# A change to a kernel

A Trainium2 kernel in raw Bass. Each change is traced through the code before it is run; then its result is given, and at the end why.

## The inputs

From the reference program:

~~~python
D_MODEL = 1024
BATCH = 1
SEQ = 256
DEPTH = 1
D_FF = 2816
RMS_EPS = 1e-6
N_DIR = 2
D_HYENA = 512
HYENA_ORDER = 2
HYENA_BANDS = 16
HYENA_EMB = 2 * HYENA_BANDS + 1
HYENA_FFN = 64
HYENA_MIN_DECAY = abs(math.log(1e-2)) / 1.5
HYENA_MAX_DECAY = abs(math.log(1e-2)) / 0.3
FILTER_EPS = 1e-6
D_RWKV = 512
RWKV_HEAD = 64
RWKV_HEADS = D_RWKV // RWKV_HEAD
DECAY_LORA = 64
AAA_LORA = 64
GATE_LORA = 160
GN_EPS = 64e-5
N_HY_IN = 3 * D_HYENA
N_RW_IN = 3 * D_RWKV + N_DIR * (DECAY_LORA + AAA_LORA) + GATE_LORA
N_GATE = 2 * D_MODEL
N_IN = N_HY_IN + N_RW_IN + N_GATE
MEM_LEN = 256
SB_HEADS = 16
SB_HEAD_DIM = 64
SB_WIDTH = SB_HEADS * SB_HEAD_DIM
SB_BLOCK = 128
SSM_EXPAND = 2
SSM_INNER = SSM_EXPAND * D_MODEL
SSM_HEAD_DIM = 64
SSM_HEADS = SSM_INNER // SSM_HEAD_DIM
SSM_GROUPS = 4
SSM_STATE = 128
SSM_CONV = 4
SSM_CHUNK = 128
SSM_CONV_DIM = SSM_INNER + 2 * SSM_GROUPS * SSM_STATE
XA_HEADS = 4
XA_HEAD_DIM = D_MODEL // XA_HEADS
_drawn_inputs = setup_inputs
def setup_inputs(seed=0):
    out = dict(first_inputs(seed))
    for name, value in second_inputs(seed + 1).items():
        if name != "x":
            out[name + "_2"] = value
    return out
def setup_inputs(seed=0):
    import zlib
    import numpy as np
    out = dict(_drawn_inputs(seed))
    spreads = {}
    factors = {'rw_w2': 2.896,
     'rw_k_k': 4.417,
     'rw_k_a': 2.758,
     'rw_ln_w': 3.828,
     'rw_ln_b': 8.0,
     'conv_b_2': 6.218,
     'g_ssm_norm_2': 4.191,
     'g_post_mix_2': 3.531,
     'g_pre_xa_2': 4.541,
     'g_mem_2': 3.031,
     'g_post_xa_2': 11.116,
     'g_pre_ffn_2': 10.798,
     'g_post_ffn_2': 22.275}
    for name, (base, spread) in spreads.items():
        noise = np.random.default_rng([zlib.crc32(name.encode()), seed]).standard_normal(out[name].shape)
        drawn = base * np.exp(spread * noise) if base else spread * noise
        out[name] = __import__('jax').numpy.asarray(drawn.astype(out[name].dtype))
    for name, factor in factors.items():
        out[name] = (out[name] * factor).astype(out[name].dtype)
    return out
~~~

## The kernel

This version passes the check below. Parts that the changes do not touch are left out, as marked.

~~~python
import math
from contextlib import ExitStack
import numpy as np
import concourse.bass as bass
from concourse import mybir
F32 = mybir.dt.float32
F32R = mybir.dt.float32r
ALU = mybir.AluOpType
ACT = mybir.ActivationFunctionType
AX = mybir.AxisListType
P = 128
T = 256
TB = T // P
D = 1024
KD = D // P
# ... lines 16 to 22 left out
CH = 32
# ... lines 24 to 26 left out
RING = 4
# ... lines 28 to 68 left out
PARAMS = {}
_n = 0
for _name, _cols in [
    ("ffn1_norm", KD), ("mix_norm", KD), ("ffn2_norm", KD), ("final_norm", KD), ("g_pre_mix", KD),
# ... lines 73 to 77 left out
]:
    PARAMS[_name] = (_n, _cols)
    _n += _cols
NPARAMS = _n
TABLES = {}
_n = 0
for _name, _cols in [
    ("ident", P), ("ones", P), ("head_ones", P), ("upper", 2 * P), ("level_n", P), ("level_t", 5 * P),
# ... lines 86 to 92 left out
def tables():
# ... lines 94 to 96 left out
    t["ones"] = np.ones((P, P))
# ... lines 98 to 107 left out
    before = (i[:, None] < i[None]).astype(float)
    t["causal"] = np.concatenate([before, np.ones((P, P)), before], 1)
# ... lines 110 to 125 left out
    tt = pos / np.float32(T - 1)
# ... lines 127 to 134 left out
    for name, (at, cols) in TABLES.items():
        out[:, at:at + cols] = t[name]
# ... lines 137 to 139 left out
        self.index, self.engine, self.order = {}, [], []
# ... lines 141 to 250 left out
def build_program(nc, w, params_in, tables_in, x_in, mem_in, lora_in, filt_in, decay_in, out):
    jobs = plan_jobs()
    counts = {}
    with ExitStack() as ctx:
        sems = {}
        def S(name):
            if name not in sems:
                sems[name] = ctx.enter_context(nc.semaphore(name))
                counts[name] = 0
            return sems[name]
# ... lines 261 to 274 left out
        ctx.enter_context(nc.sbuf_tensor("below_split", [P, words - base_words - split_words], F32))
        act_parts = ctx.enter_context(nc.sbuf_tensor("act_parts", [P, 2 * KF * T], F32R))
        h_parts = ctx.enter_context(nc.sbuf_tensor("h_parts", [P, 2 * KD * T], F32R))
        ring_parts = ctx.enter_context(nc.sbuf_tensor("ring_parts", [P, 2 * RING * KD * P], F32R))
        ACT_HI, ACT_LO = (act_parts[:, i * KF * T:(i + 1) * KF * T].rearrange("p (a b) -> p a b", a=KF) for i in range(2))
        H_HI, H_LO = (h_parts[:, i * KD * T:(i + 1) * KD * T].rearrange("p (a b) -> p a b", a=KD) for i in range(2))
        W_HI, W_LO = (ring_parts[:, i * RING * KD * P:(i + 1) * RING * KD * P]
                      .rearrange("p (a b c) -> p a b c", a=RING, b=KD) for i in range(2))
        top = [0]
        def cut(cols, *shape):
            if top[0] < base_words:
                assert top[0] + cols <= base_words
                a = base[:, top[0]:top[0] + cols]
            else:
                a = stages[:, top[0] - base_words:top[0] - base_words + cols]
            top[0] += cols
            assert top[0] <= words, top[0]
            if len(shape) == 2:
                a = a.rearrange("p (a b) -> p a b", a=shape[0], b=shape[1])
            if len(shape) == 3:
                a = a.rearrange("p (a b c) -> p a b c", a=shape[0], b=shape[1], c=shape[2])
            if len(shape) == 4:
                a = a.rearrange("p (a b c d) -> p a b c d", a=shape[0], b=shape[1], c=shape[2], d=shape[3])
            return a
        par = cut(NPARAMS)
        tab_split = TABLES["dft"][0]
        tab = cut(tab_split)
        x = cut(KD * T, KD, T)
        h = cut(KD * T, KD, T)
        ring = cut(RING * KD * P, RING, KD, P)
        root = cut(T)
        rs = cut(T)
        lora = cut(4 * HY, 4, HY)
        gate_tmp = cut(2 * T, 2, T)
        rs2 = gate_tmp[:, 0]
        c_mid = cut(28)
        c_fb = cut(2)
        c_ka = cut(4)
        c_a = cut(1)
        eps = cut(1)
        one_col = cut(1)
        gain_sq = cut(KD)
        assert base_words - top[0] in (0, 1)
        top[0] = free_from = base_words
        act_raw = cut(KF * T, KF, T)[:, 0:2]
        sq = cut(KD * T, KD, T)
        sq2 = sq.rearrange("p (a b) c -> p a (b c)", a=4)
        x2 = x.rearrange("p (a b) c -> p a (b c)", a=4)
        def param(name, i=0, rows=P):
            at, cols = PARAMS[name]
            assert i < cols
            return par[0:rows, at + i:at + i + 1]
        def table(name, rows=P):
            at, cols = TABLES[name]
            return tab[0:rows, at:at + cols]
        ident, ones, head_ones = table("ident"), table("ones"), table("head_ones")
        upper = table("upper").rearrange("p (a b) -> p a b", a=2)
        level_t = table("level_t").rearrange("p (a b) -> p a b", a=5)
        gates_dram = nc.dram_tensor("gates_dram", (P, 8, 2 * T), F32, kind="Internal").ap()
        psum = ctx.enter_context(nc.psum_tensor("psum", [P, 8, 512], F32))
        LP = [psum[:, i, :] for i in range(2)]
        MB = [psum[:, 2 + i, :] for i in range(BANKS)]
# ... lines 337 to 343 stand in the diff
        G = cut(KH * T, KH, T)
        KK = cut(KH * T, KH, T)
        BON = cut(KH * T, KH, T)
        Y = cut(KH * T, KH, T)
        rwkv_from = top[0]
        L = cut(KH * T, KH, T)
        A = cut(KH * T, KH, T)
        AR = cut(2 * KH * T, KH, TB, 2, P)
        BE = cut(KH * T, KH, T)
        KA = cut(KH * T, KH, T)
        hat_from = top[0]
        BH = cut(KH * T, KH, T)
        KHAT = cut(KH * T, KH, T)
        hat_to = top[0]
        TM = {n: cut(TB * HY, TB, HY) for n in ("v", "alpha", "beta", "kappa")}
        BX = cut(4 * 4 * 2 * P, 4, 4, 2, P)
        KX = cut(4 * 4 * 2 * P, 4, 4, 2, P)
        WT = cut(KH * T, KH, T)
        AV = cut(TB * HY, TB, HY)
        EEND = cut(KH * NCH)
        tr_from = top[0]
        RV = cut(KH * T, KH, T)
        C = BE
        EP, EX, EN = C, KA, BH
        top[0] = tr_from
        TN = cut(4 * HY, 4, 4, P)
        TT = cut(4 * HY, 4, 4, P)
        rwkv_top = top[0]
        top[0] = hat_from
        BT = cut(2 * HY, 2, 4, P)
        PR = cut(2 * HY, 2, 4, P)
        assert top[0] <= hat_to
        top[0] = tr_from
        HS = cut((NCH + 1) * KH * 64, NCH + 1, KH * 64)
        SA = cut(TB * HY, TB, 2, HY // 2)
        assert top[0] <= rwkv_top
        top[0] = rwkv_from
        FK = cut(2 * NFREQ * HY, ORDERS, NFREQ, HY)
        FKP = cut(2 * HY, ORDERS, HY)
        sin_in = cut(T)
        sin_k = cut(T)
        sin_out = cut(2 * T, 2, T)
        assert top[0] == hat_from
        late_tab = cut(TB * 2 * T + NFREQ * T + T)
        dft = late_tab[:, 0:TB * 2 * T].rearrange("p (a b) -> p a b", a=TB)
        idft = late_tab[:, TB * 2 * T:TB * 2 * T + NFREQ * T].rearrange("p (a b) -> p a b", a=NFREQ)
        feats = late_tab[:, TB * 2 * T + NFREQ * T:]
        filt_w = cut(2 * 64 + 4 * HY)
        spectra_from = top[0]
        fsum = cut(2 * 2 * HY, ORDERS, TB, HY)
        fdiff = cut(2 * 2 * HY, ORDERS, TB, HY)
        fnorm = cut(2 * HY, ORDERS, HY)
        env_from = top[0]
        env = cut(4 * 2 * HY, TB, 4, HY)
        decay_row = cut(4 * HY, 4, HY)
        top[0] = env_from
        ZF = cut(4 * HY, 4, HY)
        Z1, Z2 = BON, KK
        top[0] = spectra_from
        ZT = cut(TB * HY, TB, HY)
        YF = cut(NFREQ * HY, NFREQ, HY)
# ... lines 405 to 452 left out
        def tell(ins, name, n=1):
            ins.then_inc(S(name), n)
            counts[name] += n
            return counts[name]
# ... lines 457 to 477 left out
        def over(a, n):
            return a.unsqueeze(1).broadcast_to([a.shape[0], n, a.shape[1]])
        def along(a, n):
            return a.unsqueeze(2).broadcast_to([a.shape[0], a.shape[1], n])
        NORMS = ["ffn1_norm", "mix_norm", "ffn2_norm", "final_norm", "g_pre_mix", "g_mem", "g_post_mix",
                 "g_pre_xa", "g_post_xa", "g_pre_ffn", "g_post_ffn"]
        X_VERSION = {"mix_norm": 1, "ffn2_norm": 2, "final_norm": 3, "g_pre_mix": 4, "g_pre_xa": 5, "g_pre_ffn": 6}
# ... lines 485 to 500 left out
        def split_tiles(eng, make, first, end):
            loops = (end - first) // RING
            if loops > 1:
                with eng.Fori(0, loops) as it:
                    for i in range(RING):
                        make(eng, first + i, it)
            else:
                loops = 0
            for n in range(first + RING * loops, end):
                make(eng, n)
        block = ctx.enter_context(nc.Block())
        @block.sync
        def _(sp):
            w_tile = [w[n] for n in range(RING)]
            for s in range(RING):
                sp.dma_start(ring[:, s].rearrange("p a b -> p (a b)"), w_tile[s]).then_inc(landed[s], 16)
            def refill(m, split, it=None):
                slot = m % RING
                if split:
                    value = SPLIT_RANK[m] + 1
                    sp.wait_ge(S("low_ready"), value if it is None else RING * it + value)
                else:
                    sp.wait_ge(S("tile_used"), m + 1 if it is None else RING * it + (m + 1))
                n = m + RING
                sp.dma_start(flat(ring[:, slot]), w[n] if it is None else w[RING * it + n]).then_inc(landed[slot], 16)
            for first, end, split in RUNS:
                end = min(end, TILES - RING)
                loops = (end - first) // RING
                if loops > 1:
                    with sp.Fori(0, loops) as it:
                        for i in range(RING):
                            refill(first + i, split, it)
                else:
                    loops = 0
                for m in range(first + RING * loops, end):
                    refill(m, split)
        @block.tensor
        def _(pe):
            begun = [0]
            accs = [0]
            blocks_split = [0]
            def mm(o, l, r, start=True, stop=True, loose=False):
                return pe.matmul(o, l, r, start=start, stop=stop, skip_group_check=loose)
            def begin(name):
                i = jobs.index[name]
                assert i == begun[0], (name, i, begun)
                begun[0] += 1
                if i >= BANKS:
                    wait_emptied(pe, jobs.order[i - BANKS][0])
                return MB[i % BANKS]
            def banks_idle():
                for name, engine, _ in reversed(jobs.order[:begun[0]][-BANKS:]):
                    wait_emptied(pe, name)
                if accs[0]:
                    pe.wait_ge(S("acc_read"), accs[0])
            def done(ins):
                tell(ins, "job_done")
            def wait_tile(n, it=None):
                value = 16 * (n // RING + 1)
                pe.wait_ge(landed[n % RING], value if it is None else 16 * it + value)
                return ring[:, n % RING]
            def norm_sum(i):
# ... lines 563 to 573 stand in the diff
                return mm(o, l_lo, r_hi, start=False, stop=stop, loose=loose)
            def wait_parts(n, it=None):
                value = SPLIT_RANK[n] + 1
                pe.wait_ge(S("low_ready"), value if it is None else RING * it + value)
                return W_HI[:, n % RING], W_LO[:, n % RING]
            def pair(name, j, rhs, it=None, parts_of=None, parts=(H_HI, H_LO)):
                g = FIRST_PAIR[name] + j
                if g >= 2:
                    engine, before = PAIR_OWNER[g - 2]
                    pe.wait_ge(S(engine + "_freed_pair"), before + 1 if it is None else before + 1 + 2 * it)
                for half in range(2):
                    if 2 * j + half >= COUNT[name]:
                        break
                    n = START[name] + 2 * j + half
                    dst = LP[g % 2][:, half * T:half * T + T]
                    if name in SPLIT:
                        hi, lo = wait_parts(n, it)
                        for k in range(KD):
                            if parts_of is not None and half == 0:
                                pe.wait_ge(S("h_low"), KD * parts_of + k + 1)
                            m = mm3(dst, hi[:, k], lo[:, k], parts[0][:, k], parts[1][:, k], k == 0, k == KD - 1)
                    else:
                        tile = wait_tile(n, it)
                        for k in range(KD):
                            m = mm(dst, tile[:, k], rhs[:, k], start=k == 0, stop=k == KD - 1)
                    m.then_inc(S("tile_used"), 1)
            def ups(name, rhs, version):
                if name not in SPLIT:
                    pe.wait_ge(S("h_ready"), KD * version)
                pairs = PAIRS[name]
                for j in range(min(2, pairs)):
                    pair(name, j, rhs, None, SPLIT_VERSION[version] if name in SPLIT and j == 0 else None)
                loops = (pairs - 2) // 2
                if COUNT[name] % 2:
                    loops = 0
                if loops > 1:
                    with pe.Fori(0, loops) as it:
                        pair(name, 2, rhs, it)
                        pair(name, 3, rhs, it)
                else:
                    loops = 0
                for j in range(2 + 2 * loops, pairs):
                    pair(name, j, rhs)
            def acc_tile(n, rhs, first, last, it=None):
                tile = wait_tile(n, it)
                for m_ in range(KD):
                    m = mm(ACC[m_ // 2][:, (m_ % 2) * T:(m_ % 2) * T + T], tile[:, m_], rhs,
                           start=first and m_ % 2 == 0, stop=last, loose=True)
                m.then_inc(S("tile_used"), 1)
            def downs(name, rhs):
                banks_idle()
                if name in SPLIT:
                    for k in range(COUNT[name]):
                        hi, lo = wait_parts(START[name] + k)
                        slot = blocks_split[0] % KD
                        blocks_split[0] += 1
                        pe.wait_ge(S("block_low"), blocks_split[0])
                        for m_ in range(KD):
                            m = mm3(ACC[m_ // 2][:, (m_ % 2) * T:(m_ % 2) * T + T], hi[:, m_], lo[:, m_],
                                    H_HI[:, slot], H_LO[:, slot], k == 0 and m_ % 2 == 0,
                                    k == COUNT[name] - 1, loose=True)
                        m.then_inc(S("tile_used"), 1)
# ... lines 636 to 640 left out
            def ffn_down(name, index):
                banks_idle()
                n0 = START[name]
                def one(k, it=None):
# ... lines 645 to 647 left out
                    at = k if it is None else RING * it + k
                    for m_ in range(KD):
                        m = mm3(ACC[m_ // 2][:, (m_ % 2) * T:(m_ % 2) * T + T], hi[:, m_], lo[:, m_],
                                ACT_HI[:, at], ACT_LO[:, at], it is None and k == 0 and m_ % 2 == 0,
                                it is None and k == KF - 1, loose=True)
# ... lines 653 to 661 left out
            def by_token(name, src, parts=(H_HI, H_LO), after_tile=None):
                banks_idle()
                for k in range(COUNT[name]):
# ... lines 665 to 668 left out
                    for b in range(TB):
                        at = slice(b * P, b * P + P)
                        for half in range(2):
                            cols = slice(half * HY, half * HY + HY)
                            if name in SPLIT:
                                m = mm3(ACC[2 * b + half], parts[0][:, k, at], parts[1][:, k, at], hi[:, cols], lo[:, cols],
                                        k == 0, k == COUNT[name] - 1, loose=True)
                            else:
                                m = mm(ACC[2 * b + half], src[:, k, at], tile[:, cols],
                                       start=k == 0, stop=k == COUNT[name] - 1, loose=True)
# ... lines 679 to 689 left out
            def fill(what, limit):
# ... lines 691 to 711 left out
                for k in range(4 * (i % 2), 4 * (i % 2) + 4):
                    m = mm(bank[:, half * T:half * T + T], tile[:, k], h[:, k], start=k == 0, stop=k == KD - 1, loose=True)
# ... lines 714 to 748 left out
            for d in range(2):
# ... lines 750 to 825 left out
                for c in range(NCH):
                    b, r = c // 4, slice(CH * (c % 4), CH * (c % 4) + CH)
                    if c % 4 == 0:
# ... lines 829 to 832 left out
                        for e in range(2):
                            for q in range(KH):
                                hd = 2 * q + e
                                u, hh = 2 * b + hd // 4, hd % 4
                                m = mm(o2[e][:, q * 64:q * 64 + 64], TT[:, u, hh], AV[:, b, hd * 64:hd * 64 + 64],
                                       start=q == 0, stop=c == 0, loose=True)
                    if c:
                        fill("hyena", 12 * d + 4 * (1 + c // 3))
                        pe.wait_ge(S("state_ready"), 7 * d + c)
                        for e in range(2):
                            er = slice(64 * e, 64 * e + 64)
                            for q in range(KH):
                                m = mm(o2[e][r, q * 64:q * 64 + 64], WT[er, q, c * CH:c * CH + CH],
                                       HS[er, c, q * 64:q * 64 + 64], start=False, stop=True, loose=True)
# ... lines 847 to 852 left out
                    for hd in range(8):
                        q, e = hd // 2, slice(64 * (hd % 2), 64 * (hd % 2) + 64)
                        mm(LP[c % 2][e, q * 64:q * 64 + 64], TM["kappa"][r, b, hd * 64:hd * 64 + 64],
                           TM["v"][r, b, hd * 64:hd * 64 + 64], start=hd < 2, stop=False, loose=True)
                    fill("hyena", 12 * d + 4 * (1 + c // 3))
                    pe.wait_ge(S("sa_ready"), 8 * d + c + 1)
                    for hd in range(8):
                        q, e = hd // 2, slice(64 * (hd % 2), 64 * (hd % 2) + 64)
                        m = mm(LP[c % 2][e, q * 64:q * 64 + 64], TM["beta"][r, b, hd * 64:hd * 64 + 64],
                               SA[r, b, hd % 2, q * 64:q * 64 + 64], start=False, stop=True, loose=True)
# ... lines 863 to 866 left out
                for pr in range(2):
                    o = begin(("y", d, pr))
                    for qq in range(2):
                        q = 2 * pr + qq
                        for e in range(2):
                            er = slice(64 * e, 64 * e + 64)
                            hd = 2 * q + e
                            for b in range(TB):
                                u, hh = 2 * b + hd // 4, hd % 4
                                cols = slice(qq * T + b * P, qq * T + b * P + P)
                                mm(o[er, cols], SA[:, b, e, q * 64:q * 64 + 64], BX[:, u, hh, 1],
                                   start=qq == 0 and b == 0, stop=False, loose=True)
                                m = mm(o[er, cols], TM["v"][:, b, hd * 64:hd * 64 + 64], KX[:, u, hh, 1],
                                       start=False, stop=True, loose=True)
                                for cc in range(4):
                                    if 4 * b + cc == 0:
                                        continue
                                    at = qq * T + b * P + cc * CH
                                    m = mm(o[er, at:at + CH], HS[er, 4 * b + cc, q * 64:q * 64 + 64],
                                           AR[er, q, b, 1, cc * CH:cc * CH + CH], start=False, stop=True, loose=True)
# ... lines 887 to 917 left out
            for o_ in range(ORDERS):
                pe.wait_ge(S("filt_sq"), 4 * (o_ + 1))
                o = begin(("filter_norm", o_))
                for i in range(4):
                    m = mm(o, ones, ZSQ[:, o_, i], start=i == 0, stop=i == 3)
# ... lines 923 to 976 left out
            def scores_into(o, i, start, stop):
                q, r = i // 2, slice(64 * (i % 2), 64 * (i % 2) + 64)
                mm(o[:, 0:T], K2[r, q, 0:P], Q[r, q, :], start=start, stop=stop, loose=True)
                return mm(o[:, T:T + P], K2[r, q, P:T], Q[r, q, P:T], start=False, stop=stop, loose=True)
            for n in range(8 + 2):
# ... lines 982 to 985 left out
                for hd in (2 * n - 2, 2 * n - 1):
                    if 1 <= n < 9:
# ... lines 988 to 991 left out
                        mm(o[:, 0:T], table("tri"), lm[:, 0:T], start=False, stop=False, loose=True)
                        mm(o[:, P:T], ones, lm[:, T:T + P], start=False, stop=True, loose=True)
                        done(mm(o[:, T:T + P], table("tri"), lm[:, T:T + P], start=False, stop=True, loose=True))
                if n >= 2:
                    q = n - 2
                    o = begin(("attend", q))
                    for e in range(2):
# ... lines 999 to 1002 left out
                        mm(o[r, 0:T], V2[:, 0, hd * 64:hd * 64 + 64], wa[:, 0:T], start=True, stop=False, loose=True)
                        m = mm(o[r, P:T], V2[:, 1, hd * 64:hd * 64 + 64], wa[:, T:T + P], start=False, stop=True, loose=True)
# ... lines 1005 to 1016 left out
            for g0 in range(0, 4, 2):
                o = begin(("cb", g0))
                for gg in range(2):
                    for b in range(TB):
                        at = (gg * TB + b) * P
                        m = mm(o[:, at:at + P], XBC[:, 16 + g0 + gg, b * P:b * P + P], XBC[:, 20 + g0 + gg, b * P:b * P + P])
# ... lines 1023 to 1034 left out
            def decay_rows(t):
                g, b, half = TURN[t]
                o = begin(("decay_rows", t))
                for i in range(4):
                    hd = 8 * g + 4 * half + i
                    m = mm(o[:, i * P:i * P + P], ident[0:32, hd:hd + 1].broadcast_to([32, P]),
                           dtf[0:32, 2, b * P:b * P + P])
                done(m)
            def ssm_y(t):
# ... lines 1044 to 1049 left out
                for i in range(4):
                    hd = 8 * g + 4 * half + i
                    dst = o[64 * (i % 2):64 * (i % 2) + 64, (i // 2) * P:(i // 2) * P + P]
                    m = mm(dst, XTM[:, b, hd * 64:hd * 64 + 64], DM[:, t % 2, i],
                           start=i < 2, stop=b == 0, loose=True)
                    if b:
                        m = mm(dst, S0[:, g, (4 * half + i) * 64:(4 * half + i) * 64 + 64], CE[:, t % 2, i],
                               start=False, stop=True, loose=True)
# ... lines 1058 to 1067 left out
            for g0 in range(0, 4, 2):
                o = begin(("group_norm", g0))
                for gg in range(2):
                    pe.wait_ge(S("gy_sq"), g0 + gg + 1)
                    for q in range(4):
                        m = mm(o[:, gg * T:gg * T + T], ones, SQ4[:, 4 * (g0 + gg) + q], start=q == 0, stop=q == 3)
# ... lines 1074 to 1120 left out
        def _(a):
            def f(o, i, func, **kw):
                return a.activation(o, i, func, **kw)
            def root_of(i):
# ... lines 1125 to 1127 left out
                tell(f(root, SS, ACT.Sqrt, scale=1.0 / D, bias=eps[:, 0:1]), "root_ready")
# ... lines 1129 to 1160 left out
            def silus(name, version):
                n0, fp = START[name], FIRST_PAIR[name]
                before = PAIR_OWNER[fp][1]
                def one(j, it=None):
# ... lines 1165 to 1170 left out
                    f(gate_tmp[:, j % 2], LP[(fp + j) % 2][:, 0:T], ACT.Silu).then_inc(S("silu_ready"), 1)
# ... lines 1172 to 1196 left out
            a.dma_start(par, params_in).then_inc(S("in_par"), 16)
# ... lines 1198 to 1208 left out
            def taps_mid(p, it):
                bank = LP[(FIRST_PAIR["conv_in"] + p) % 2]
                at = PARAMS["tap_bias"][0]
                for half in range(2):
                    blk = 4 * it + (2 * p + half)
                    ins = f(U[:, blk], bank[:, half * T:half * T + T], ACT.Identity, scale=c_mid[:, bass.ds(blk, 1)],
                            bias=par[:, bass.ds(blk + at, 1)])
# ... lines 1216 to 1346 left out
            a.wait_ge(S("second_sum"), 1)
            tell(f(root, rs2, ACT.Sqrt, bias=eps[:, 0:1]), "root_ready")
            split_h(4)
            def conv_last(p, it):
                bank = LP[(FIRST_PAIR["xbc"] + p) % 2]
                at, bt = PARAMS["conv_w"][0] + 72, PARAMS["conv_b"][0]
                for half in range(2):
                    blk = 4 * it + (2 * p + half)
                    ins = f(XBC[:, blk], bank[:, half * T:half * T + T], ACT.Identity,
                            scale=par[:, bass.ds(blk + at, 1)], bias=par[:, bass.ds(blk + bt, 1)])
# ... lines 1357 to 1359 left out
            for at, scale in ((0, 0.125), (4, 1.0)):
                with a.Fori(0, 2) as it:
                    for p in range(2):
                        ahead("qk", at + p, it)
                        a.wait_ge(S("tile_used"), START["qk"] + 2 * (at + p) + 2 + 4 * it)
                        f(G2[:, 2 * it + (at + p)], LP[(FIRST_PAIR["qk"] + p) % 2], ACT.Copy, scale=scale)\
# ... lines 1366 to 1371 left out
            def z_silu(p, it):
                bank = LP[(FIRST_PAIR["z"] + p) % 2]
# ... lines 1374 to 1416 left out
            for t in range(TURNS):
                if t + 1 < TURNS:
                    exps(t + 1)
                if t % 2:
                    j = t // 2
                    a.wait_ge(S("tile_used"), START["gates2"] + 2 * j + 2)
                    f(G2[:, j], LP[(FIRST_PAIR["gates2"] + j) % 2], ACT.Sigmoid).then_inc(S("act_freed_pair"), 1)
# ... lines 1424 to 1439 left out
            def mem_keys(name, j, to):
                a.wait_ge(S("tile_used"), START[name] + 2 * j + 2)
                f(KM2[:, to], LP[(FIRST_PAIR[name] + j) % 2], ACT.Copy).then_inc(S("act_freed_pair"), 1)
# ... lines 1443 to 1466 left out
            def xa_queries(p, it):
                bank = LP[(FIRST_PAIR["xq"] + p) % 2]
# ... lines 1469 to 1497 left out
        def _(v):
            def tt(o, i, j, op):
                return v.tensor_tensor(o, i, j, op)
# ... lines 1501 to 1505 left out
            def step(ins):
                link(v, ins, "dve_step")
# ... lines 1508 to 1532 left out
                    if split and k >= 2:
                        low_of_h(k - 2)
                if split:
                    low_of_h(KD - 2)
                    low_of_h(KD - 1)
            def residual(name, scale):
                v.wait_ge(S("tile_used"), tiles_done(name))
                for c in range(4):
                    tell(stt(x2[:, c], ACC[c], scale, x2[:, c], MUL, ADD), "x_ready")
                v.wait_ge(S("x_ready"), counts["x_ready"])
                signal("acc_read")
            def post_norm(i):
                inverse_root(i)
                for c in range(4):
                    for k in (2 * c, 2 * c + 1):
                        ins = stt(h[:, k], ACC[c][:, (k % 2) * T:(k % 2) * T + T], param(NORMS[i], k), rs, MUL, MUL)
                        if k < KD - 1:
                            step(ins)
                    if c == 3:
                        tell(ins, "acc_read")
                        v.wait_ge(S("acc_read"), counts["acc_read"])
                    tell(tt(x2[:, c], x2[:, c], flat(h[:, 2 * c:2 * c + 2]), ADD), "x_ready")
            def ffn_mul(name, index):
                n0, fp = START[name], FIRST_PAIR[name]
                def low_of_act(j, it=None):
                    value = KF * index + j + 1
                    v.wait_ge(S("act_high"), value if it is None else value + 2 * it)
                    at = j if it is None else 2 * it + j
                    tt(ACT_LO[:, at], act_raw[:, j % 2], ACT_HI[:, at].bitcast(F32), SUB).then_inc(S("act_low"), 1)
                def one(j, it=None):
                    for n in (n0 + 2 * j + 2, n0 + 2 * j + 3):
                        make_low(v, n, it)
                    value = KF * index + j + 1
                    v.wait_ge(S("silu_ready"), value if it is None else value + 2 * it)
                    if j >= 2:
                        v.wait_ge(S("act_low"), value - 2 if it is None else value - 2 + 2 * it)
                    tt(act_raw[:, j % 2], gate_tmp[:, j % 2], LP[(fp + j) % 2][:, T:2 * T], MUL)\
                        .then_inc(S("dve_freed_pair"), 1)
                    if it is not None or j:
                        low_of_act(j - 1, it)
                one(0)
                one(1)
                with v.Fori(0, (KF - 2) // 2) as it:
                    one(2, it)
                    one(3, it)
                low_of_act(KF - 1)
                down = n0 + 2 * KF
                split_tiles(v, make_low, down + 2, down + KF + (0 if name == "ffn3_up" else 2))
                counts["dve_freed_pair"] += KF
            def ahead(name, j, it=None):
                for n in (START[name] + 2 * j + 2, START[name] + 2 * j + 3):
                    make_low(v, n, it)
            tell(v.memset(eps, EPS), "consts")
            tell(v.memset(one_col, 1.0), "consts")
            v.wait_ge(S("in_par"), 32)
            at_p, at_m, at_n = (PARAMS[n][0] for n in ("tap_prev", "tap_mid", "tap_next"))
            step(ts(c_mid[:, 0:16], par[:, at_p:at_p + 16], -1.0, MUL, 1.0, ADD))
            step(tt(c_mid[:, 0:16], c_mid[:, 0:16], par[:, at_n:at_n + 16], SUB))
            tell(v.tensor_copy(c_mid[:, 16:28], par[:, at_m + 16:at_m + 28]), "coefs")
            step(ts(c_ka, par[:, PARAMS["k_a"][0]:PARAMS["k_a"][0] + 4], -1.0, MUL, 1.0, ADD))
            step(ts(c_fb[0:64], par[0:64, PARAMS["sin_b"][0]:PARAMS["sin_b"][0] + 2], param("sin_f", 0, 64), MUL))
            v.wait_ge(S("coefs"), 1)
# ... lines 1595 to 1603 stand in the diff
            residual("ffn1_down", 0.5)
            norm(1, h, x, "h_ready", None, True)
            def taps(p, it):
                bank = LP[(FIRST_PAIR["conv_in"] + p) % 2]
                v.wait_ge(S("mid_ready"), 2 * it + (p + 1))
                for half in range(2):
                    blk = 4 * it + (2 * p + half)
                    src = bank[:, half * T:half * T + T]
                    stt(U[:, blk, 1:T], src[:, 0:T - 1], par[:, bass.ds(blk + at_p, 1)], U[:, blk, 1:T], MUL, ADD)\
                        .then_inc(S("tap_step"), 1)
                v.wait_ge(S("tap_step"), 4 * it + (2 * p + 2))
                for half in range(2):
                    blk = 4 * it + (2 * p + half)
                    src = bank[:, half * T:half * T + T]
                    ins = stt(U[:, blk, 0:T - 1], src[:, 1:T], par[:, bass.ds(blk + at_n, 1)], U[:, blk, 0:T - 1], MUL, ADD)
                ins.then_inc(S("dve_freed_pair"), 1)
            with v.Fori(0, 3) as it:
                for p in range(2):
                    ahead("conv_in", p, it)
                    taps(p, it)
            ahead("conv_in", 6)
            taps(0, 3)
            taps(1, 3)
            counts["dve_freed_pair"] += 8
            v.wait_ge(S("dve_freed_pair"), counts["dve_freed_pair"])
            for q in range(KH):
                ins = ts(KK[:, q], U[:, 4 + q], param("k_k", q), MUL)
            tell(ins, "kk_raw")
            for half in range(2):
                o = wait_filled(v, ("key_norm", half))
                emptied(ts(flat(BON[:, 2 * half:2 * half + 2]), o, 1e-24, MAX), ("key_norm", half))
            v.wait_ge(S("kk_root"), 1)
            step(v.reciprocal(flat(BON), flat(BON)))
            step(tt(flat(KK), flat(KK), flat(BON), MUL))
            v.wait_ge(S("in_tab"), 16)
            def prepare(d, i):
                def R(s):
                    return s[:, :, ::-1] if d else s
                if i == 0:
                    wait_emptied(v, ("rate_lora", d, 1))
                    tell(v.tensor_tensor_scan(flat(C), table("keep32"), flat(L), 0.0, MUL, ADD), "cum_ready")
                    v.wait_ge(S("cum_ready"), 2 * d + 1)
                elif i == 1:
                    tell(tt(flat(EX), flat(C), flat(L), SUB), "cum_ready")
                    v.wait_ge(S("cum_ready"), 2 * d + 2)
                elif i == 2:
                    for q in range(KH):
                        ins = ts(L[:, q], A[:, q], param("k_a", q), MUL, c_ka[:, q:q + 1], ADD)
                    step(ins)
                elif i == 3:
                    step(tt(L, L, R(U[:, 4:8]), MUL))
                else:
                    step(tt(A, A, R(KK), MUL))
            def hyena_taps(r):
                v.wait_ge(S("hyena_mid"), r + 1)
                for half in range(2):
                    blk, src = 16 + 2 * r + half, GB[:, half * T:half * T + T]
                    ins = stt(U[:, blk, 1:T], src[:, 0:T - 1], param("tap_prev", blk), U[:, blk, 1:T], MUL, ADD)
                step(ins)
                for half in range(2):
                    blk, src = 16 + 2 * r + half, GB[:, half * T:half * T + T]
                    ins = stt(U[:, blk, 0:T - 1], src[:, 1:T], param("tap_next", blk), U[:, blk, 0:T - 1], MUL, ADD)
# ... lines 1666 to 1669 left out
            for d in range(2):
# ... lines 1671 to 1712 left out
                for c in range(NCH):
# ... lines 1714 to 1733 left out
                    st = LP[c % 2][:, 0:KH * 64].rearrange("p (a b) -> p a b", a=KH)
                    if c:
                        fr = HS[:, c].rearrange("p (a b) -> p a b", a=KH)
                        step(tt(to, fr, ends[:, :, c:c + 1].broadcast_to([P, KH, 64]), MUL))
# ... lines 1738 to 1806 left out
                    emptied(tt(FK[:, o_, m_], o, fnorm[:, o_], MUL), ("filter_dft", o_, m_))
                wait_emptied(v, ("filter_dft", o_, 3))
                step(v.tensor_copy(FKP[:, o_], FK[:, o_, 0]))
                step(v.memset(FK[0:1, o_, 2], 0.0))
                o = wait_filled(v, ("nyquist", o_))
                emptied(tt(FKP[0:1, o_], o[0:1], fnorm[0:1, o_], MUL), ("nyquist", o_))
            wait_emptied(v, ("nyquist", 1))
            for o_ in range(ORDERS):
                for pr in range(2):
                    re, im = FK[:, o_, pr], FK[:, o_, 2 + pr]
                    re_im = FKP[:, o_] if pr == 0 else re
                    o = wait_filled(v, ("dft", o_, pr))
                    tt(ZF[:, 0], o, re, MUL)
                    emptied(tt(ZF[:, 1], o, im, MUL), ("dft", o_, pr))
                    o = wait_filled(v, ("dft", o_, 2 + pr))
                    tt(ZF[:, 2], o, im, MUL)
                    emptied(tt(ZF[:, 3], o, re_im, MUL), ("dft", o_, 2 + pr))
                    wait_emptied(v, ("dft", o_, 2 + pr))
                    tt(YF[:, pr], ZF[:, 0], ZF[:, 2], SUB)
                    tell(tt(YF[:, 2 + pr], ZF[:, 1], ZF[:, 3], ADD), "spectrum_ready")
                    v.wait_ge(S("spectrum_ready"), counts["spectrum_ready"])
                if o_:
                    make_low(v, START["rw_out"])
                    make_low(v, START["rw_out"] + 1)
                    for k in range(KH):
                        low_of_block(Y, k)
                zin, dst, xg = (U[:, 24:28], Z1, U[:, 16:20]) if o_ == 0 else (Z1, Z2, U[:, 20:24])
                for half in range(2):
                    o = wait_filled(v, ("idft", o_, half))
                    for qq in range(2):
                        q = 2 * half + qq
                        step(stt(dst[:, q], zin[:, q], param("hy_d", 4 * o_ + q), o[:, qq * T:qq * T + T], MUL, ADD))
                    s2 = slice(2 * half, 2 * half + 2)
                    emptied(tt(flat(dst[:, s2]), flat(dst[:, s2]), flat(xg[:, s2]), MUL), ("idft", o_, half))
                    wait_emptied(v, ("idft", o_, half))
            m12 = M1.rearrange("p (a b) c -> p a (b c)", a=4)
            def gated(name, gate, prev, sem, free=True):
                v.wait_ge(S("tile_used"), tiles_done(name))
                for c in range(4):
                    ins = tt(gate[:, c], ACC[c], gate[:, c], MUL)
                tell(ins, "acc_read")
                v.wait_ge(S("acc_read"), counts["acc_read"])
                if prev is not None:
                    dst, other = prev
                    for c in range(4):
                        ins = tt(dst[:, c], gate[:, c], other[:, c], ADD)
                    tell(ins, sem)
            n0 = START["rw_out"]
            split_tiles(v, make_low, n0 + 2, n0 + 4)
            for k in range(KH):
                low_of_block(Z2, k)
            make_low(v, n0 + 4)
            v.wait_ge(S("gate_in"), 16)
            gated("rw_out", GATE2[:, 4:8], None, None)
            split_tiles(v, make_low, n0 + 5, n0 + 10)
            gated("hy_out", GATE2[:, 0:4], (m12, GATE2[:, 4:8]), "merged")
            for k in range(KD):
                low_of_block(M1, k)
                make_low(v, START["w_out"] + k + 2)
            residual("w_out", 1.0)
            norm(2, h, x, "h_ready", None, True)
            ffn_mul("ffn2_up", 1)
# ... lines 1869 to 1876 stand in the diff
            v.wait_ge(S("x_ready"), counts["x_ready"])
            norm(4, h, x, "h_ready", None, True)
            at_w = PARAMS["conv_w"][0]
            def taps4(p, it):
                bank = LP[(FIRST_PAIR["xbc"] + p) % 2]
                v.wait_ge(S("mid2_ready"), 2 * it + (p + 1))
                for s in (1, 2, 3):
                    if s > 1:
                        v.wait_ge(S("tap4_step"), 4 * it + (2 * p + s - 1))
                    for half in range(2):
                        blk = 4 * it + (2 * p + half)
                        src = bank[:, half * T:half * T + T]
                        ins = stt(XBC[:, blk, s:T], src[:, 0:T - s], par[:, bass.ds(blk + (at_w + 24 * (3 - s)), 1)],
                                  XBC[:, blk, s:T], MUL, ADD)
                    ins.then_inc(S("tap4_step") if s < 3 else S("dve_freed_pair"), 1)
            with v.Fori(0, 6) as it:
                for p in range(2):
                    ahead("xbc", p, it)
                    taps4(p, it)
            counts["dve_freed_pair"] += 12
            make_low(v, START["dt"] + 2)
            v.wait_ge(S("tile_used"), tiles_done("dt"))
            bank = LP[FIRST_PAIR["dt"] % 2]
            r = slice(0, 32)
            tell(ts(dtf[r, 0], bank[r, 0:T], param("dt_bias", 0, 32), ADD), "dve_freed_pair")
            split_tiles(v, make_low, START["qk"] + 2, START["z"] + 2)
            v.wait_ge(S("tile_used"), tiles_done("v"))
            for b in range(TB):
                for half in range(2):
                    ins = v.tensor_copy(V2[:, b, half * HY:half * HY + HY], ACC[2 * b + half])
            tell(ins, "acc_read")
            split_tiles(v, make_low, START["z"] + 2, START["z"] + COUNT["z"])
            v.wait_ge(S("dve_freed_pair"), counts["dve_freed_pair"])
            tell(stt(dtf[r, 1], dtf[r, 0], -1.0, dtf[r, 0], MUL, MIN), "dt_neg")
            for n in range(8 + 2):
                if n == 1:
                    v.wait_ge(S("dt_log"), 1)
                    step(stt(dtf[r, 0], dtf[r, 0], 0.0, dtf[r, 1], MAX, ADD))
                    step(ts(dtf[r, 3], dtf[r, 0], c_a[r, 0:1], MUL))
                    step(v.memset(dtf[r, 5], 1.0))
                    step(v.memset(dtf[r, 5, 0:T:P], 0.0))
                    step(v.tensor_tensor_scan(dtf[r, 2], dtf[r, 5], dtf[r, 3], 0.0, MUL, ADD))
                    tell(ts(dtf[r, 4, 0:P], dtf[r, 2, 0:P], -1.0, MUL, dtf[r, 2, P - 1:P], ADD), "dte_arg")
                if n < 8:
                    for hd in (2 * n, 2 * n + 1):
                        o = wait_filled(v, ("scores", hd))
                        if hd >= 4:
                            v.wait_ge(S("log_ready"), hd - 3)
                        step(ts(SP[:, hd % 4], o[:, 0:3 * P], 0.0, MAX))
                        tell(stt(NEG[:, hd % 4], SP[:, hd % 4], -2.0, o[:, 0:3 * P], MUL, ADD), "neg_abs")
                    for hd in (2 * n, 2 * n + 1):
                        v.wait_ge(S("neg_log"), hd + 1)
                        emptied(tt(SP[:, hd % 4], SP[:, hd % 4], NEG[:, hd % 4], ADD), ("scores", hd))
                if n >= 2:
                    o = wait_filled(v, ("attend", n - 2))
                    emptied(v.tensor_copy(OT[:, n - 2], o[:, 0:T]), ("attend", n - 2))
            for g0 in range(0, 4, 2):
                o = wait_filled(v, ("cb", g0))
                emptied(tt(CBT[:, g0:g0 + 2].rearrange("p a b c -> p (a b) c"), four(o), over(table("until"), 4), MUL),
                        ("cb", g0))
            wait_emptied(v, ("small_turns",))
# ... lines 1938 to 2047 left out
        def _(g_):
# ... lines 2049 to 2055 left out
            for d in range(2):
                g_.wait_ge(S("dir_ready"), d + 1)
                ends = EEND.unsqueeze(2).broadcast_to([P, KH * NCH, CH])
# ... lines 2059 to 2096 left out
def weight_stream(i):
# ... lines 2098 to 2110 left out
    at = np.cumsum([0, D, D, D, 2 * D, 3 * D, 32, D, D])
    q, k, v, z, xbc, dt, ga, gs = (w2[:, at[n]:at[n + 1]] for n in range(8))
# ... lines 2113 to 2130 left out
def parameters(i):
# ... lines 2132 to 2139 left out
    p = {n: cols(i[n]) for n in ("ffn1_norm", "mix_norm", "ffn2_norm", "final_norm")}
# ... lines 2141 to 2151 left out
    for name, (_, n) in PARAMS.items():
        assert p[name].shape == (P, n), (name, p[name].shape)
    return np.concatenate([p[name] for name in PARAMS], 1)
# ... lines 2155 to 2180 left out
~~~

## The check

Each version is built for the chip and then run in the instruction-level simulator with its race detector on. The run must end, and the outputs must be finite and agree with the reference within bounds. A version can fail by a data race, a semaphore race, a deadlock, NaN or inf, wrong values, a read of memory that it has not written, or a refusal by the build. The simulator fills memory that was never written with NaN and refuses most reads of bytes that still belong to an earlier tile.

## Change 1, to the kernel above

~~~diff
--- before.py
+++ after.py
@@ -337,7 +337,7 @@
         ACC = [psum[:, 2 + i, :] for i in range(4)]
         GB = psum[:, 7, :]
         GATE_BANK = [GB, LP[0], LP[1], GB, LP[0], LP[1], GB, LP[0]]
-        SS2 = psum[:, 7, T:2 * T]
+        SS2 = LP[0][:, 0:T]
         SS = psum[:, 7, 0:T]
         top[0] = free_from
         U = cut(28 * T, 28, T)
@@ -563,11 +563,12 @@
                 for c in range(4):
                     pe.wait_ge(S("sq_ready"), 4 * sums_before(i) + c + 1)
                     for k in (2 * c, 2 * c + 1):
-                        m = mm(SS, ones, sq[:, k], start=k == 0, stop=k == KD - 1, loose=i == 3)
-                        if i == 3:
-                            m = mm(SS2, gain_sq[:, k:k + 1].broadcast_to([P, P]), sq[:, k], start=False,
-                                   stop=k == KD - 1, loose=True)
+                        m = mm(SS, ones, sq[:, k], start=k == 0, stop=k == KD - 1)
                 tell(m, "ssq_done")
+                if i == 3:
+                    for k in range(KD):
+                        m = mm(SS2, gain_sq[:, k:k + 1].broadcast_to([P, P]), sq[:, k], start=k == 0, stop=k == KD - 1)
+                    tell(m, "second_psum")
             def mm3(o, l_hi, l_lo, r_hi, r_lo, start, stop, loose=False):
                 mm(o, l_hi, r_hi, start=start, stop=False, loose=loose)
                 mm(o, l_hi, r_lo, start=False, stop=False, loose=loose)
@@ -1595,9 +1596,9 @@
             signal("coefs")
             for c in range(4):
                 v.wait_ge(S(f"in_x{c}"), 16)
-            step(tt(gain_sq, par[:, PARAMS["final_norm"][0]:PARAMS["final_norm"][0] + KD],
-                    par[:, PARAMS["final_norm"][0]:PARAMS["final_norm"][0] + KD], MUL))
             norm(0, h, x, "h_ready", START["ffn1_up"], True)
+            at = PARAMS["final_norm"][0]
+            step(tt(gain_sq, par[:, at:at + KD], par[:, at:at + KD], MUL))
             v.wait_ge(S("c_a_exp"), 1)
             step(ts(c_a[0:32], c_a[0:32], -1.0, MUL))
             ffn_mul("ffn1_up", 0)
@@ -1869,8 +1870,10 @@
             residual("ffn2_down", 0.5)
             inverse_root(3)
             step(stt(rs2, rs, 1.0 / D, rs, MUL, MUL))
-            tell(tt(rs2, rs2, SS2, MUL), "second_sum")
             for k in range(KD):
+                if k == 4:
+                    v.wait_ge(S("second_psum"), 1)
+                    tell(tt(rs2, rs2, SS2, MUL), "second_sum")
                 ins = stt(x[:, k], x[:, k], param(NORMS[3], k), rs, MUL, MUL)
                 if k % 2:
                     tell(ins, "x_ready")
~~~

### Trace

1. Inventory.
- Hunk 1: `SS2` moves from `psum[:, 7, T:2 * T]` (bank 7) to `LP[0][:, 0:T]` (bank 0, columns 0 to 255). `SS` stays in bank 7.
- Hunk 2: in `norm_sum`, the SS chain becomes plain for every i. After `tell(m, "ssq_done")`, i == 3 runs a second chain of 8 matmuls into `SS2`, then `tell(m, "second_psum")`.
- Hunk 3: the DVE write of `gain_sq` moves from before to after `norm(0, ...)`, with a new local `at`.
- Hunk 4: the DVE product `rs2 * SS2` moves from before the x loop to k == 4 inside it, behind `v.wait_ge(S("second_psum"), 1)`.

2. Bank arithmetic. `LP` is banks 0 and 1, and `MB` and `ACC` start at bank 2. `LP[0][:, 0:T]` is 256 fp32, or 1 KiB of a 2 KiB bank, and N=256 fits one matmul. The first SS2 matmul has `start=k == 0`, so k=0 clears the written bits of all of bank 0 and k=1..7 add; the stop comes at k=7. The other half of bank 0 must hold no live partial sum. Its last content is a finished `ffn2_up` pair, since every pair matmul chain ends with stop at k == KD - 1. Whether that content is still wanted is the next question.

3. Are all readers of bank 0 from `ffn2_up` finished before the SS2 chain begins? The readers are ACT's Silu of `LP[(fp + j) % 2][:, 0:T]` and DVE's multiply of columns T:2T. With KF = 2816/128 = 22, pairs j=20 and j=21 are the last users of the two LP banks. DVE waits `silu_ready` for j before its multiply, so the Silu reader precedes the DVE reader. `low_of_act(21)` waits `act_high`, which the GpSimd split of `act_raw` gives after the multiply. Then DVE reaches `residual("ffn2_down", 0.5)`, behind `tile_used` for the whole down projection, and posts `x_ready`. The norm's squares are made from that x and PE waits `sq_ready` at `4 * sums_before(3) + c + 1` for c=0..3. Is j=20 covered too? `one(21)` waits for `low_of_act`-related counts and calls `low_of_act(20)`, whose `act_high` follows the j=20 multiply. Both LP banks are therefore drained, through data that the chain itself consumes. The emitters of the squares are in left-out lines; their dependence on x_ready is unchanged by the diff.

4. Does anyone touch bank 0 while PE is writing SS2? Once `ssq_done` fires, ACT runs `f(root, SS, ACT.Sqrt, ...)`, which reads bank 7 while PE writes bank 0. The Trainium skill's PSUM page makes two engines on one bank and quadrant a collision, so different banks are what is needed here. DVE meanwhile runs `inverse_root(3)`, `stt(rs2, rs, 1.0 / D, rs, ...)` and x for k=0,1,2,3, all in SBUF. At k == 4 it waits `second_psum` >= 1, attached to the last SS2 matmul. Matmuls complete in program order, so all eight have landed when it fires.

5. Who overwrites bank 0 after the DVE read? The next printed PE user of LP is `xbc`. Its owner wait on g-2 names `ffn2_up` pairs and is already met, so it gives no protection from this read. `ahead("xbc", ...)` and `make_low` show split weights, so pair 0 goes through `pe.wait_ge(S("h_low"), KD * parts_of + k + 1)` at half 0, k=0, before its first matmul. That low part belongs to h of norm 4, made with the root of `rs2`, which ACT computes after `a.wait_ge(S("second_sum"), 1)`. That increment sits on the very instruction that reads SS2. PE is in order, so pair 1 lies behind pair 0 too. The bank is closed on this side.

6. Is `sq` kept long enough? Before, `ssq_done` covered both chains; now the SS2 chain still reads `sq[:, 0..7]` after `ssq_done`. A writer gated on `ssq_done` alone would race. After `ssq_done` the printed ACT lines write only `root`, then wait for `second_sum`; DVE writes `rs`, `rs2` and `x`. None lies in `sq`, which is in the stage area while those are in `base`. `XBC` and later stage tensors are written after xbc matmuls, behind `second_sum`. The lines just before 1346 on ACT and any staged DMA are left out; nothing printed places a write there.

7. Semaphores. `second_psum` has one increment of 1 (only i == 3 reaches it) and one wait at 1. `second_sum` still has one increment and one wait at 1. `ssq_done` keeps one increment per `norm_sum`; for i == 3 `m` is now the last SS matmul, so SS is complete when it fires. Could there be a cycle? DVE at k=4 waits only for PE; PE's SS2 chain has no wait beyond the `sq_ready` values already met, and does not need x. ACT waits for DVE. There is no loop.

8. `rs2` at k == 4: its earlier write is in `step(...)`, which links on `dve_step`, so the same-engine read follows completion. No instruction for k=0..3 writes `rs2` or `rs`. The product reads one PSUM tensor and one SBUF tensor, which is legal for VectorE. ACT then overwrites `root`; DVE's earlier read of `root` in `inverse_root(3)` was before `rs` existed, hence earlier than `second_sum`. Norm 4 rewrites `rs` only after `v.wait_ge(S("x_ready"), counts["x_ready"])`, and the count of four tells in the loop is unchanged.

9. `gain_sq`, moved after `norm(0, ...)`. Its operand `par` is loaded behind `in_par` >= 32, awaited above. The only printed reader is norm_sum(3). The `step` completes on DVE before `ffn_mul("ffn1_up", 0)`, and DVE's later `x_ready` leads to the squares and `sq_ready` for PE. The tile is written and ordered before use. `at` is a plain local; the helpers printed define their own `at`, and `at_p`, `at_m`, `at_n` keep theirs.

10. Values. SS2 = sum of gain² times x² over 8 blocks, the same 8 fp32 terms as before. `rs2 = rs² / D * SS2` is unaffected by x[:, 0:4] having been scaled, because it reads sq, rs and SS2 rather than x. The stationary `broadcast_to([P, P])` operand is the same as the earlier form.

11. Weighing. No printed line gives a fault. The riskiest access is the SS2 write and read in bank 0, closed ahead by the drained `ffn2_up` pairs and behind by `second_sum` before `h_low`. The longer read of `sq` past `ssq_done` is the remaining exposure, resting partly on unseen lines. The forecast is that the version passes.

Verdict before the run: it passes the check (chance of passing: 87 in 100).

### Result

The version passed the check.

## Why change 1 passed

A near version failed with a data race:

~~~text
PsumBankConflict: PSUM bank conflict (core 0): Activation READ(psum) and the earlier PE WRITE(psum) both use PSUM bank 7, partitions 0-31, and nothing orders them: the earlier instruction is PE instruction #5454 and engine Activation is only synchronized with PE instructions through #5446.
Prior Instruction I-4136 :  PE Matmult out=[dt.float32@psum_set+3840:[[4096, 128], [1, 256]]] in=[dt.float32@stages_set+7424:[[38040, 128], [1, 256]], dt.float32@base_set+15167:[[15168, 128], [0, 128]]] start_tensor_calc=False stop_tensor_calc=True tile_size=(128, 128) tile_position=(0, 0)  update:S[second_psum]++1
[cut]
~~~

From that version to this one:

~~~diff
--- before.py
+++ after.py
@@ -338,5 +338,5 @@
         GB = psum[:, 7, :]
         GATE_BANK = [GB, LP[0], LP[1], GB, LP[0], LP[1], GB, LP[0]]
-        SS2 = psum[:, 7, T:2 * T]
+        SS2 = LP[0][:, 0:T]
         SS = psum[:, 7, 0:T]
         top[0] = free_from
~~~

The weak point is the interval after `tell(m, "ssq_done")`. That increment lets Activation run `f(root, SS, ACT.Sqrt, ...)` on bank 7 while PE goes straight on to the eight second-sum matmuls. `SS2 = LP[0][:, 0:T]` puts those in bank 0, so the two engines share no bank.

The near version kept `psum[:, 7, T:2 * T]`. Its message shows this: offset 3840 is 7 * 512 + 256, the second half of bank 7. The stages offset 7424 is 22 * 256 + 7 * 256, so the named write is the k = 7 matmul, and it carries `second_psum`. Activation was synchronized only through PE #5446. The conflicting write is #5454, eight later, matching the eight second-sum matmuls now issued after `ssq_done`. The message does not print the reading instruction; it is likely the Sqrt on `SS`. Disjoint columns do not help, since the message and the Trainium skill's PSUM page both count the bank and partitions.

Bank 0 is free by then: `ffn2_up` pairs are consumed before the squares that PE awaits. The DVE read waits for `second_psum` and itself posts `second_sum`, which Activation awaits before the root used for norm 4, so the first `xbc` matmul comes later.

On a chip. No chip run of this version is shown, and a pass in the simulator leaves that open.

The trace in hindsight. The forecast was right. Step 4 decided it: `SS` is read in bank 7 while PE writes bank 0, which is the pair the near version got wrong. Steps 3 and 5 closed the reuse of bank 0 before and after. Steps 3, 5, 6 and 8 leaned in part on left-out lines: where the squares are written, how `h_low` follows the root, where `XBC` lies and who else writes the stage area, and the body of `inverse_root`. The run settles, for the checker, the longer read of `sq` past `ssq_done` and the reuse of bank 0.

To carry over. When a PSUM matmul chain is moved behind the increment that releases another engine's read, check that its output bank differs from the bank being read, not merely its columns, and that the borrowed bank's earlier readers and next writer are ordered around it.
